# A change to a kernel

A Trainium2 kernel in raw Bass. Each change is traced through the code before it is run; then its result is given, and at the end why.

## The inputs

From the reference program:

~~~python
D_MODEL = 1024
BATCH = 1
SEQ = 256
DEPTH = 2
GRID_W = 64
CTX_LEN = 256
D_MIX = D_MODEL
HEAD_DIM = 64
ATT_W = D_MIX // 2
N_HEADS = ATT_W // HEAD_DIM
N_KV_HEADS = 2
GQA_GROUP = N_HEADS // N_KV_HEADS
KV_W = N_KV_HEADS * HEAD_DIM
CONV_W = D_MIX // 4
FOUR_W = D_MIX - ATT_W - CONV_W
FOUR_HEADS = 4
FOUR_HEAD_DIM = FOUR_W // FOUR_HEADS
CONV_K = 31
WINDOW = 128
BLOCK = 128
ROPE_BASE = 10000.0
EPS = 1e-6
NEG_INF = -1e30
SPLITS = (ATT_W, KV_W, KV_W, ATT_W, CONV_W, CONV_W, CONV_W, FOUR_W, FOUR_W)
IN_W = ATT_W + 2 * KV_W + ATT_W + 3 * CONV_W + 2 * FOUR_W
DEPTH_2 = 1
ROPE_THETA = 10000.0
RMS_EPS = 1e-6
Q_BLOCK = 128
A_HEADS = 8
A_KV_HEADS = 2
IDX_HEADS = 4
IDX_DIM = 64
TOPK_MAX = 256
B_PATTERNS = ((128, 1), (512, 4), (2048, 16))
B_N_GROUPS = 3
B_HEADS = 8
MEM_LEN = 256
M_HEADS = 4
M_HEAD_DIM = 128
BRANCH_WIDTH = 512
N_BRANCHES = 3
MOE_GROUPS = 4
EXPERTS_PER_GROUP = 4
N_EXPERTS = 16
MOE_TOPK = 2
EXPERT_HIDDEN = 512
IN_WIDTH = 6212
def setup_inputs(seed=0):
    out = dict(first_inputs(seed))
    for name, value in second_inputs(seed + 1).items():
        if name != "x":
            out[name + "_2"] = value
    return out
def setup_inputs(seed=0):
    import zlib
    import numpy as np
    out = dict(_drawn_inputs(seed))
    spreads = {}
    factors = {'attn_sink': 8.0,
     'conv_b': 3.333,
     'conv_ln_g': 4.75,
     'conv_ln_b': 3.989,
     'b_four': 4.503,
     'g_mem_2': 8.0,
     'b_gate_2': 2.725,
     'b_group_2': 29.84,
     'b_sub_2': 43.792,
     'g_final_2': 7.774,
     'g_ffn_2': 6.942}
    for name, (base, spread) in spreads.items():
        noise = np.random.default_rng([zlib.crc32(name.encode()), seed]).standard_normal(out[name].shape)
        drawn = base * np.exp(spread * noise) if base else spread * noise
        out[name] = jnp.asarray(drawn.astype(out[name].dtype))
    for name, factor in factors.items():
        out[name] = (out[name] * factor).astype(out[name].dtype)
    return out
~~~

## The kernel

This version passes the check below. Parts that the changes do not touch are left out, as marked.

~~~python
from contextlib import ExitStack
import numpy as np
import concourse.bass as bass
from concourse import mybir
ALU = mybir.AluOpType
ACT = mybir.ActivationFunctionType
AX = mybir.AxisListType
F32 = mybir.dt.float32
P = 128
D = 1024
KT = D // P
SEQ = 256
# ... lines 13 to 34 left out
GATES = IN1 - len(FIRST1)
FIRST_PAIRED = (4 + FIRST1.index(KK)) // 2
PER_STEP = (2, 4)
GATE_STEPS = (1, 3, 7, 10, 13, 16, 40, 42)
EARLY = len(GATE_STEPS)
LAG = {"l0": 2, "l1": 2, "abm": 2}
HELD = 6
# ... lines 42 to 58 stand in the diff
NORM_ORDER = (((0, 1),), ((0,), (1,)))
PAIRED = ((KK, QQ), (QQ + 1, QQ + 2), (QQ + 3, GF))
QUARTER = 4 * P
LO_HI = (slice(0, QUARTER), slice(QUARTER, 2 * QUARTER))
# ... lines 63 to 69 stand in the diff
V_PART, V_READ = B_PART + 14 * len(COUPLES), B_READ + 10 * len(COUPLES)
V_ADDED, V_WEIGHTS = B_ADDED + 6 * len(COUPLES), B_WEIGHTS + 8 * len(COUPLES)
# ... lines 72 to 78 left out
N_HEAD_BLOCKS = DEPTH * (ADA + IN1 + KT) - 4 * ADA_BLOCKS + IN2 + 8 + ADA + 12 + KT
FIRST_OUT = (4 + len(FIRST1) + sum(n if what == "gate" else 4 * n for what, _, _, n in SEQUENCE if what == "ada") + GATES) // 2
FIRST_OUT = (FIRST_OUT, FIRST_OUT + (KT + 2 + IN1) // 2)
FILL_UNIT = [(4 + len(FIRST1)) // 2 + sum(1 if f[0] == "gate" else 2 * f[3] for f in SEQUENCE[:SEQUENCE.index(("gate", x, 0, 7))])
             for x in range(GATE_PAIRS)]
# ... lines 84 to 133 left out
def constants():
# ... lines 135 to 149 left out
    def rope(c, table, half, pos_of):
        d = i % 32
        freq = f(10000.0) ** (-np.arange(half, dtype=f) / f(half))
        ang = (pos_of[d // half][:, tok].astype(f) * freq[d % half][:, None]).astype(f)
# ... lines 154 to 178 left out
def build(nc, w_stream, ada_in, x_in, mem_in, cols_in, wfour_in, wsmall_in, c0_in, c1_in, c2_in, slots_in, mv_kept, mem_kept, slots, rows, out):
    ctx = ExitStack()
    with ctx:
# ... lines 182 to 187 left out
        H = sb("H", [P, 2, KT, SEQ])
        PR = sb("PR", [P, 2 * IN1, SEQ])
# ... lines 190 to 204 left out
        SQ = sb("SQ", [P, 2, 512])
# ... lines 206 to 219 left out
        CM = sb("CM", [P, TT, N_EXP])
# ... lines 221 to 248 left out
        E1 = PR.rearrange("p t n -> p (t n)")
        TK = E1[:, 0:2048].rearrange("p (t n) -> p t n", t=TT)
        TE = E1[:, 2048:3072].rearrange("p (k n) -> p k n", k=KT)
        SG = E1[:, 3072:3584]
        HT = c0[:, C0["ones_d"][0]:C0["tri"][1]].rearrange("p (k n) -> p k n", k=4)
        YS = E1[:, 4608:5632]
        SEL = E1[:, 5632:5888].rearrange("p (t n) -> p t n", t=TT)
        PX = E1[:, 5888:5888 + TT * EC].rearrange("p (t n) -> p t n", t=TT)
        MK1 = E1[:, 6032:6064].rearrange("p (t n) -> p t n", t=TT)
        CN = E1[:, 6064:6072]
# ... lines 259 to 263 left out
        S_IN = [[E1[:, a + QUARTER * q:a + QUARTER * (q + 1)] for q in range(3)] for a in (6144, 7680)]
        S_IN.append([E1[:, 512 * t:512 * (t + 1)] for t in (VV, FU, FU + 1)])
        H0 = H[:, 0, :, :].rearrange("p k n -> p (k n)")
        spare = [E1[:, QUARTER * q:QUARTER * (q + 1)] for q in (FU, FU + 1)] + [NB[:, QUARTER * q:QUARTER * (q + 1)] for q in range(4)]
        spare += [H0[:, QUARTER * q:QUARTER * (q + 1)] for q in range(4)]
# ... lines 269 to 276 stand in the diff
        T_OUT = [T_OUT, [YB[:, k:k + 4, 1, a:a + P] for k in (0, 4) for a in (0, P)]]
        spare = [P1[:, t:t + 2, 1, :] for t in (0, 2, QQ, QQ + 2, FU, GA, GA + 2, GA + 4)]
# ... lines 279 to 286 left out
        M_S = [[E1[:, 512 * (3 * x + q):512 * (3 * x + q + 1)] for q in range(3)] for x in range(2)]
# ... lines 288 to 292 left out
        B_Z = SQ[:, 0, 0:SEQ].rearrange("p (x n) -> p x n", x=2)
        G_Z = SQ[:, 0, 0:SEQ].rearrange("p (x n) -> p x n", x=2)
        V_Z = SQ[:, 1, :].rearrange("p (b n) -> p b n", b=2)
        RF = {}
# ... lines 297 to 306 left out
        sc = ctx.enter_context(nc.psum_tensor("sc", [P, 2, 1024], F32))
        Y1, X0, H1 = (x.rearrange("p k n -> p (k n)") for x in (Y, X[:, 0, :, :], H[:, 1, :, :]))
        ASIDE = {
            0: UN[:, 0:2048], 1: UN[:, 2048:4096], 2: SP[:, 0:2048], 3: SP[:, 2048:4096], 4: SP[:, 4096:6144],
            5: E1[:, 6144:8192], 6: E1[:, 8192:10240], 7: CW[:, 0:2048], 8: CW[:, 2048:4096], 9: MORE[:, 0:2048], 10: X1[:, 0:2048],
            11: Y1[:, 0:2048], 12: Y1[:, 2048:4096], 19: H1[:, 0:2048], 21: X0[:, 0:2048]}
        SPLIT = {20: (NB[:, 1024:2048], SQ.rearrange("p b n -> p (b n)")), SPLIT_PLACE: (E1[:, 3584:4608], NB[:, 0:1024])}
        split_in = {n: sem(f"split_in{n}") for n in SPLIT}
        aside_in = {n: sem(f"aside_in{n}") for n in ASIDE}
        ADA0 = [x.rearrange("p (k n) -> p k n", n=512) for x in (
            Y1[:, 0:2048], Y1[:, 2048:4096], *(E1[:, a:a + 2048] for a in range(0, 10240, 2048)), MORE[:, 0:2048])]
        ada_landed = [sem(f"ada_landed{b}") for b in range(ADA_BLOCKS)]
# ... lines 319 to 338 left out
        aux_ready, aux_taken = sem("aux_ready"), sem("aux_taken")
        scores_ready, scores_taken = sem("scores_ready"), sem("scores_taken")
        bias_ready, probs_ready, sink_in = (sem(n) for n in ("bias_ready", "probs_ready", "sink_in"))
        fill_ready, fill_taken, gates_act, gated = (sem(n) for n in ("fill_ready", "fill_taken", "gates_act", "gated"))
        probs_scaled, gates_in = sem("probs_scaled"), sem("gates_in")
        silu_c, sinks_ready, pads_ready = sem("silu_c"), sem("sinks_ready"), sem("pads_ready")
        sq_ready, sq_added = sem("sq_ready"), sem("sq_added")
# ... lines 346 to 348 left out
        weights_mixed, tokens_mixed, half_in = (sem(n) for n in ("weights_mixed", "tokens_mixed", "half_in"))
        quarter_made, quarter_read, quarter_added = (sem(n) for n in ("quarter_made", "quarter_read", "quarter_added"))
# ... lines 351 to 356 left out
        four_ready, four_taken = sem("four_ready"), sem("four_taken")
# ... lines 358 to 488 left out
        turn = {}
# ... lines 490 to 493 left out
        def _(pe):
            mm, tr = nc.tensor.matmul, nc.tensor.transpose
            at = {"lin": 0, "aux": 0, "block": 0, "sq": 0, "owed": 0, "open": 0}
            def lin_bank(key=None):
# ... lines 498 to 501 left out
                if key is not None:
                    turn[key] = n
                return lin[n % 2]
            def aux_bank(key=None):
# ... lines 506 to 509 left out
                if key is not None:
                    turn[key] = n
# ... lines 512 to 552 left out
            def paired_in(n):
                w, (s1, s2, s4) = unit_of_pair(), S_IN[n]
                lo, hi = LO_HI
                t1, t3, t2, t4 = T_IN
                alpha, beta, gamma = in_banks(n)
                if n < 2:
                    pe.wait_ge(open_taken, n + 1)
                    pe.wait_ge(aux_taken, at["aux"])
                    pe.wait_ge(fill_taken, ADA_BLOCKS)
# ... lines 562 to 580 left out
            def paired_out(first_p):
# ... lines 582 to 587 left out
                for p in couple:
# ... lines 589 to 592 left out
                    else:
                        pe.wait_ge(gated, KT * layer + 2)
                        pe.wait_ge(fill_taken, ADA_BLOCKS + len(FILLS[0]) + layer * len(FILLS[1]))
                        if layer == 0:
                            pe.wait_ge(quarter_added, F_ADDED + 7 * GATE_PAIRS)
# ... lines 598 to 608 left out
                for p in couple:
                    pe.wait_ge(tokens_mixed, OUT_TOKENS + 4 * layer + 1)
                    pe.wait_ge(weights_mixed, 4 * (OUT_MIX + p) + 1)
# ... lines 612 to 615 left out
                for p in couple:
                    pe.wait_ge(quarter_read, OUT_READ + out_at(p, 1))
                    pe.wait_ge(weights_mixed, 4 * (OUT_MIX + p) + 3)
                    pe.wait_ge(tokens_mixed, OUT_TOKENS + 4 * layer + 3)
# ... lines 620 to 623 left out
                for p in couple:
                    pe.wait_ge(quarter_read, OUT_READ + out_at(p, 5))
                    pe.wait_ge(weights_mixed, 4 * (OUT_MIX + p) + 4)
                    quarter(out_banks(p)[2], S_OUT[p][2], second[:, 0:4, :], start=False).then_inc(quarter_made, 1)
                for p in couple:
                    pe.wait_ge(quarter_read, OUT_READ + out_at(p, 7))
                    pe.wait_ge(tokens_mixed, OUT_TOKENS + 4 * layer + 4)
# ... lines 631 to 633 left out
            def gate_quarter(x, q):
                n, (lo, hi), (s1, s2, s4), (t1, t3, t2, t4) = 7 * x + q, LO_HI, S_FILL, T_FILL
                if q == 0:
# ... lines 637 to 648 stand in the diff
                    m = quarter(fill_bank(q), w[:, 0, lo], H[:, 0, 0:4, :])
                if q == 1:
                    m = quarter(fill_bank(q), w[:, 0, hi], H[:, 0, 4:8, :])
                if q == 2:
                    pe.wait_ge(weights_mixed, 4 * (F_MIX + x) + 1)
                    pe.wait_ge(tokens_mixed, F_TOKENS + 1)
                    m = quarter(fill_bank(q), s1, t1)
                if q == 3:
# ... lines 657 to 663 stand in the diff
                    m = quarter(fill_bank(q), s4, H[:, 1, 4:8, :])
                if q == 6:
# ... lines 666 to 668 left out
            def fill(layer, i):
                ns = 2 - layer
                step = FILL_STEPS[layer][i] if i < len(FILL_STEPS[layer]) else None
                if layer == 0 and step and step[0] == "gate":
# ... lines 673 to 684 stand in the diff
                        if k0 == 0:
                            filling["w"] = block_of_weights()
                        for k in range(k0, k0 + PER_STEP[layer]):
                            m = mm(bank[:, 0:ns * SEQ], filling["w"][:, k, :], H[:, 0:ns, k, :],
# ... lines 689 to 700 stand in the diff
                pe.wait_ge(sq_added, (KT - 1) * at["sq"])
                for x, bank in enumerate(banks):
# ... lines 703 to 714 left out
            def ada_step(bank, k0):
                used_up = at["owed"]
                w = [block_of_weights().rearrange("p k m -> p (k m)") for _ in range(ADA_BLOCKS)]
# ... lines 718 to 724 stand in the diff
            def ada_turned(chunk, rows):
                bank = aux_bank(("mod", chunk))
                for c in range(4):
                    m = tr(bank[:, c * P:(c + 1) * P], rows[:, c * P:(c + 1) * P], t0("ident"))
                m.then_inc(aux_ready, 1)
# ... lines 730 to 733 left out
            def token_tiles(key, tiles, after_all=None):
                w = [unit_of_weights() for _ in range(2)]
                for n, (src, tt, width) in enumerate(tiles):
                    bank = lin_bank((*key, n))
                    last = after_all is None and n == len(tiles) - 1
                    for k in range(KT):
                        m = mm(bank[:, 0:width], src[:, k, tt * P:(tt + 1) * P], w[k // 4][:, k % 4, 0:width],
                               start=k == 0, stop=k == KT - 1)
                        if last and k == 3:
                            m.then_inc(unit_free, 1)
                        elif k < KT - 1:
# ... lines 745 to 754 left out
            def turn_tile(key, n_done, v, n):
                pe.wait_ge(lin_taken, n_done + 1)
                bank = aux_bank(("turn", key))
                for j in range(n):
                    m = tr(bank[:, j * P:(j + 1) * P], SQ[:, v % 2, j * P:(j + 1) * P], t0("ident"))
                m.then_inc(aux_ready, 1)
            def attention(name, between):
                items, lag = STAGES[name], LAG[name]
                n_pairs = len(items) // 2
                for p in range(n_pairs + lag + 1):
# ... lines 765 to 792 left out
                    for q in valued(name, p, n_pairs, lag):
# ... lines 794 to 803 left out
                        m.then_inc(aux_ready, 1)
# ... lines 805 to 814 left out
            def ada_block(b):
                bank = sc[:, b % 2, 512:1024]
                if b >= 2:
                    pe.wait_ge(fill_taken, b - 1)
# ... lines 819 to 822 left out
                m.then_inc(fill_ready, 1)
            def ada_folded(b):
                bank = aux_bank(("mod", 0, b))
                pe.wait_ge(fill_taken, b + 1)
# ... lines 827 to 830 left out
                m.then_inc(aux_ready, 1)
# ... lines 832 to 854 left out
            w4 = [block_of_weights() for _ in range(4)]
            pe.wait_ge(first_root, 2)
            for b in range(ADA_BLOCKS):
                for t in range(4):
# ... lines 859 to 861 left out
                    if b == ADA_BLOCKS - 1:
                        m.then_inc(lin_ready if t < 2 else open_ready, 1)
                    elif t == 1:
                        ada_block(b + 1)
                    elif t == 2:
                        ada_folded(b + 1)
            for layer in range(DEPTH):
                L = f"l{layer}"
                ns = 2 if layer == 0 else 1
                for t in TILES1[4:] if layer == 0 else TILES1:
# ... lines 872 to 888 left out
                    if layer == 0 and t in sum(PAIRED, ()):
                        if t in (p[0] for p in PAIRED):
                            paired_in([p[0] for p in PAIRED].index(t))
# ... lines 892 to 897 left out
                pe.wait_ge(lin_taken, turn[L, "tok", 3] + 1)
# ... lines 899 to 908 left out
                m.then_inc(aux_ready, 1)
                pe.wait_ge(lin_taken, turn[L, "dft", ns - 1] + 1)
                for t in range(2):
# ... lines 912 to 917 left out
                    m.then_inc(aux_ready, 1)
                pe.wait_ge(conv_sq, layer + 1)
                bank = lin_bank((L, "var"))
                for t in range(2):
                    m = mm(bank[:, 0:n], t0("ones_c"), SQ[:, t, 0:n], start=t == 0, stop=t == 1)
                m.then_inc(lin_ready, 1)
                pe.wait_ge(roped, 5 * (layer + 1))
                pe.wait_ge(open_taken, 2)
                if layer:
# ... lines 927 to 932 stand in the diff
            def sixteenth(dst, left, right, start=True):
                for i in range(4):
# ... lines 935 to 938 left out
            def paired_values(g):
                lo, hi = (unit_of_weights() for _ in range(2))
# ... lines 941 to 1000 left out
            for t in range(IN2):
# ... lines 1002 to 1005 left out
                if t in COUPLES:
                    paired_queries(COUPLES.index(t))
# ... lines 1008 to 1012 left out
                if t == AV + 13:
                    pe.wait_ge(quarter_read, V_READ + 5 * 3)
                    pe.wait_ge(quarter_added, V_ADDED + 3 * 3)
                    turn_tile(("in2", AV), turn["in2", AV], 0, TT)
                if t == BQ:
# ... lines 1018 to 1021 left out
                    m.then_inc(aux_ready, 1)
# ... lines 1023 to 1036 left out
            pe.wait_ge(aux_taken, turn["turn", ("in2", AV)] + 1)
            pe.wait_ge(idx_mask, 1)
            def paired_gates(c):
# ... lines 1040 to 1044 left out
                for x in range(2):
                    assert at["block"] // UNIT == gate_unit(c, x)
                    w[x] = unit_of_pair()
                    if c == 0 and x == 0:
                        pe.wait_ge(scores_taken, scored_first["abm"] + len(STAGES["abm"]))
                        pe.wait_ge(fill_taken, GATES_FROM + EARLY)
# ... lines 1051 to 1079 left out
            def early_gate(i):
                if i in GATE_STEPS:
                    n = GATES_FROM + GATE_STEPS.index(i)
                    pe.wait_ge(fill_taken, n - 1)
                    product(sc[:, n % 2, 512:512 + SEQ], lambda k: H[:, 0, k, :]).then_inc(fill_ready, 1)
# ... lines 1085 to 1087 left out
            for mp in range(4):
# ... lines 1089 to 1093 left out
                for b in range(3):
                    w = block_of_weights()
                    for i in range(2):
# ... lines 1097 to 1101 left out
                        m.then_inc(aux_ready, 1)
# ... lines 1103 to 1149 left out
            for t in range(4, KT):
                pe.wait_ge(quarter_read, M_READ + m_at(t % 2, 2))
                bank = aux_bank(("out2", t))
                product(bank[:, 0:SEQ], lambda k: H[:, 1, k, :]).then_inc(aux_ready, 1)
# ... lines 1154 to 1157 left out
            pe.wait_ge(aux_taken, turn["out2", KT - 2] + 1)
# ... lines 1159 to 1165 left out
            for tt in range(TT):
                if tt:
                    pe.wait_ge(aux_taken, turn["out2", KT - 1] + 1)
# ... lines 1169 to 1173 left out
            pe.wait_ge(aux_taken, turn["out2", KT - 1] + 1)
# ... lines 1175 to 1188 left out
            mm(bank[:, 16:32], one, MK1[:, 0, :], start=False, stop=True).then_inc(aux_ready, 1)
# ... lines 1190 to 1192 left out
            m.then_inc(aux_ready, 1)
            residual(1)
            turn["residual"] = at["lin"]
            pe.wait_ge(aux_taken, turn["places"] + 1)
# ... lines 1197 to 1286 left out
        def _(sp):
# ... lines 1288 to 1293 left out
            for n, half in enumerate((slice(0, KT // 2), slice(KT // 2, KT))):
                sp.dma_start(X[:, :, half, :], x_in[:, :, half, :]).then_inc(x_in_s[n], 16)
# ... lines 1296 to 1303 left out
            full = turn["prefetch"] // SLOTS
# ... lines 1305 to 1308 left out
            for u in range(SLOTS * full, turn["prefetch"]):
                sp.wait_ge(unit_free, u - SLOTS + 1)
                load(u, u % SLOTS)
            sp.wait_ge(aux_ready, V_TURN[first["abm"] + len(STAGES["abm"]) - 1] + 1)
            for n in range(RING_AT - 8):
                sp.dma_start(ASIDE[n], w_stream[BASE + n].rearrange("p b n -> p (b n)")).then_inc(aside_in[n], 16)
            for u in range(turn["prefetch"], gate_unit(2, 2)):
# ... lines 1316 to 1322 left out
            def load_expert(u, n, halves=(0, 1)):
                w, landed, _ = place_of(n)
                src = w_stream[u] if isinstance(u, int) else w_stream[bass.ds(u, 1)].rearrange("u p b n -> (u p) b n")
                if isinstance(w, tuple):
                    for half in halves:
                        sp.dma_start(w[half], src[:, half, :]).then_inc(landed, 16)
                    return
                sp.dma_start(w.rearrange("p (b n) -> p b n", b=UNIT), src).then_inc(landed, 16)
            sp.wait_ge(aux_ready, turn["branch", KT - 1, 2] + 1)
# ... lines 1332 to 1340 left out
            sp.wait_ge(aux_ready, turn["out2", KT - 1] + 1)
# ... lines 1342 to 1344 left out
            sp.wait_ge(lin_ready, turn["residual"])
# ... lines 1346 to 1368 left out
        def _(act):
# ... lines 1370 to 1394 left out
            def squared_all(src, ns, ready, between={}):
                warm_up(ACT.Sqrt)
                for k in range(KT):
# ... lines 1398 to 1402 left out
                    elif k == 0 and at["sq"]:
                        act.wait_ge(sq_added, (KT - 1) * at["sq"])
                    fn(SQ[:, k % 2, 0:ns * SEQ], src(k), ACT.Square).then_inc(sq_ready, 1)
# ... lines 1406 to 1412 left out
            def attention(name, between):
# ... lines 1414 to 1416 left out
                for p in range(n_pairs + lag + 1):
                    between(2 * p)
                    for x in range(2):
                        if lag <= p < n_pairs + lag:
                            i = 2 * (p - lag) + x
                            it, g = items[i], first[name] + i
                            if g >= TURNED:
                                act.wait_ge(aux_ready, V_TURN[g - TURNED] + 1)
# ... lines 1425 to 1438 left out
                               accum_out=ST[:, n, 2:3]).then_inc(probs_ready, 1)
                    between(2 * p + 1)
# ... lines 1441 to 1451 stand in the diff
                        fn(SQ[:, x - 1, :], bank, ACT.Copy).then_inc(fill_taken, 1)
                    else:
                        ns = 2 - layer
                        fn(P1[:, GA + x, 0:ns, :], bank[:, 0:ns * SEQ], ACT.Copy).then_inc(fill_taken, 1)
# ... lines 1456 to 1469 left out
            def ada_block(b):
                act.wait_ge(fill_ready, b + 1)
                fn(S1[:, b, 1:513], sc[:, b % 2, 512:1024], ACT.Copy).then_inc(fill_taken, 1)
# ... lines 1473 to 1476 left out
            for b in range(ADA_BLOCKS):
# ... lines 1478 to 1481 left out
                if b < ADA_BLOCKS - 1:
# ... lines 1483 to 1497 left out
            def paired_in(n):
                t, u = PAIRED[n]
                alpha, _, gamma = in_banks(n)
# ... lines 1501 to 1517 left out
            for layer in range(DEPTH):
                L = f"l{layer}"
                ns = 2 if layer == 0 else 1
                if layer == 1:
                    squares(L, lambda k: X[:, 0:2, FINAL[k], :], 2, lambda k: act.wait_ge(quarter_read, OUT_READ + out_final(FINAL[k])))
                    act.wait_ge(gains_ready, 2)
                    for i, (k, s) in enumerate((k, s) for streams in NORM_ORDER[1] for k in range(KT) for s in streams):
                        act.wait_ge(normed[L], i + 1)
                        fn(H[:, s, k, :], H[:, s, k, :], ACT.Identity, bias=MOD[:, 1, k, s:s + 1],
                           scale=GS[:, k, s:s + 1]).then_inc(shifted[L], 1)
                if layer == 1:
                    copied_keys(0)
                    for t in (CB, CB + 1):
                        take()
                        act.wait_ge(lin_taken, turn[L, t] + 1)
                        fn(P1[:, t, 0, :], P1[:, t, 0, :], ACT.Sigmoid).then_inc(glu_gates, 1)
                for t in TILES1[2:] if layer == 1 else TILES1:
# ... lines 1535 to 1552 left out
                    if layer == 0 and t == GF:
                        for l in range(DEPTH):
                            act.wait_ge(four_ready, l + 1)
                            fn(WF[:, l, 0, :, :].rearrange("p f n -> p (f n)"), sc[:, l, 512:1024], ACT.Copy).then_inc(four_taken, 1)
# ... lines 1557 to 1561 left out
                    if layer == 0 and t in sum(PAIRED, ()):
                        if t in (p[0] for p in PAIRED):
                            paired_in([p[0] for p in PAIRED].index(t))
# ... lines 1565 to 1577 left out
                def between(i):
# ... lines 1579 to 1581 left out
                    if i == 2 * (len(STAGES[L]) // 2):
                        act.wait_ge(fill_taken, ADA_BLOCKS + len(FILLS[0]) + layer * len(FILLS[1]))
                    for k in gate_steps.get(i, ()):
                        if k == 4 and layer == 0:
                            act.wait_ge(quarter_added, F_ADDED + 7 * GATE_PAIRS)
# ... lines 1587 to 1595 left out
            act.wait_ge(aux_ready, V_TURN[first["l1"] + len(STAGES["l1"]) - 1] + 1)
# ... lines 1597 to 1599 left out
            for k in range(KT):
# ... lines 1601 to 1603 left out
                elif k == 0:
                    act.wait_ge(sq_added, (KT - 1) * at["sq"])
                t = FINAL[k]
                fn(SQ[:, k % 2, 0:SEQ], X[:, 0, t, :], ACT.Square, scale=GG[:, 1, t:t + 1])
                fn(SQ[:, k % 2, SEQ:512], X[:, 0, t, :], ACT.Square).then_inc(sq_ready, 1)
# ... lines 1609 to 1613 left out
            for t in range(IN2):
                if t == AV:
                    fn(SQ[:, 0, 0:SEQ], take()[:, 0:SEQ], ACT.Copy).then_inc(lin_taken, 1)
                elif BV <= t < BV + 12:
                    if t % 4 == 0:
                        g = (t - BV) // 4
                        alpha, _, gamma = v_banks(g)
# ... lines 1621 to 1633 left out
                elif t in COUPLES:
                    c = COUPLES.index(t)
# ... lines 1636 to 1638 left out
                    act.wait_ge(lin_taken, turn["in2", t - 1] + 1)
# ... lines 1640 to 1658 left out
                elif any(a < t < a + 4 for a in COUPLES):
                    continue
                else:
# ... lines 1662 to 1670 left out
                    if t - 4 in COUPLES:
                        c = COUPLES.index(t - 4)
# ... lines 1673 to 1678 left out
            def early_gate(i):
                if i in GATE_STEPS:
                    n = GATES_FROM + GATE_STEPS.index(i)
                    act.wait_ge(fill_ready, n + 1)
                    fn(GT(*divmod(n - GATES_FROM, 3)), sc[:, n % 2, 512:512 + SEQ], ACT.Copy).then_inc(fill_taken, 1)
# ... lines 1684 to 1687 left out
            act.wait_ge(fill_taken, GATES_FROM + EARLY)
# ... lines 1689 to 1719 left out
            for k in range(KT):
# ... lines 1721 to 1723 left out
                else:
                    act.wait_ge(aux_taken, turn["out2", t] + 1)
                if k >= 2:
                    act.wait_ge(sq_added, (KT - 1) * at["sq"] + max(1, k - 2))
                fn(SQ[:, k % 2, 0:SEQ], X[:, 0, t, :], ACT.Square).then_inc(sq_ready, 1)
# ... lines 1729 to 1737 left out
            for tt in range(TT):
                for half in range(2):
                    fn(XT[:, tt, half * 512:(half + 1) * 512], take()[:, :], ACT.Copy).then_inc(lin_taken, 1)
# ... lines 1741 to 1745 left out
            def gathered(n, halves=(0, 1)):
                for half in halves:
                    act.wait_ge(e_gathered, 2 * n + half + 1)
                    fn(TE[:, 4 * half:4 * half + 4, :].rearrange("p k n -> p (k n)"), sc[:, 0, half * 512:(half + 1) * 512],
                       ACT.Copy).then_inc(e_te_in, 1)
            gathered(0)
            def experts(i, last=False):
                act.wait_ge(e_first, i + 1)
                fn(SG, lin[0][:, :], ACT.Silu).then_inc(e_silu, 1)
                if not last:
# ... lines 1756 to 1758 left out
                if not last:
# ... lines 1760 to 1765 left out
            experts(last_pair, last=True)
# ... lines 1767 to 1769 left out
            for half in range(2):
                for tt in range(TT):
                    n, c = half * TT + tt, slice(half * 512, half * 512 + 512)
                    act.wait_ge(summed, n + 1)
                    fn(YG[half][:, tt * 512:(tt + 1) * 512], XT[:, tt, c], ACT.Square, accum_out=SS[:, half, tt:tt + 1]).then_inc(squared, 1)
# ... lines 1775 to 1783 left out
        def _(pool):
# ... lines 1785 to 1799 left out
            for n in range(len(PAIRED)):
                pool.wait_ge(fill_ready, 3 if n == 0 else 4)
                if n == 0:
                    pool.wait_ge(normed["l0"], 4 * 3)
                    pool.wait_ge(shifted_x, 2 * 3)
                else:
# ... lines 1806 to 1820 stand in the diff
                    if g in mixed_before:
                        x = mixed_before[g]
                        pool.wait_ge(quarter_made, F_PART + 7 * x - 1)
                        mixed(F_MIX + x, FILL_UNIT[x], *LO_HI, S_FILL)
# ... lines 1825 to 1833 left out
                for n in range(4):
                    if n == 2:
                        pool.wait_ge(tokens_mixed, OUT_TOKENS + 4 * layer + 4)
                    mixed(OUT_MIX + 4 * layer + n, FIRST_OUT[layer] + n, *LO_HI[::-1], S_OUT[4 * layer + n])
# ... lines 1838 to 1863 left out
        def _(dve):
# ... lines 1865 to 1870 left out
            def after(n):
                dve.wait_ge(dve_step, n)
            def take(key=None):
                n = at["aux"]
                assert key is None or turn[key] == n, (key, turn[key], n)
                at["aux"] += 1
                dve.wait_ge(aux_ready, n + 1)
                return aux[n % 2]
            def add_squares(ks, ns, total=SA):
                for k in ks:
# ... lines 1881 to 1887 left out
                    v.tensor_tensor(total[:, c], total[:, c] if k > 1 else SQ[:, 0, c], SQ[:, k % 2, c], ALU.add).then_inc(sq_added, 1)
                    if k == KT - 1:
                        at["sq"] += 1
            def norm_both(layer):
                L = f"l{layer}"
                for streams in NORM_ORDER[layer]:
                    dve.wait_ge(lin_taken, turn[f"norm{streams[-1]}"] + 1)
# ... lines 1895 to 1897 left out
                    after(step(v.reciprocal(RI[:, c], RS[:, c])))
# ... lines 1899 to 1903 left out
            def modulation(chunk):
                bank = take(("mod", chunk)).rearrange("p (c j s) -> p c j s", c=4, j=ADA_BLOCKS)
                tiles = slice(16 * chunk, 16 * (chunk + 1))
                for s in range(2):
                    ins = v.tensor_tensor(MODF[:, tiles, s].rearrange("p (j c) -> p c j", c=4), bank[:, :, :, s],
                                          col("b_ada0", 16 * chunk, 16).rearrange("p (j c) -> p c j", c=4), ALU.add)
                ins.then_inc(aux_taken, 1)
                dve.wait_ge(aux_taken, at["aux"])
            def modulation_of(b):
                two = [P, 2, 2]
                bank = take(("mod", 0, b))[:, 0:8].rearrange("p (j s) -> p j s", s=2)
# ... lines 1915 to 1928 left out
            def rope(key, x, cos, sin, halves=False, turned=None):
# ... lines 1930 to 1933 left out
                elif key is None:
                    dve.wait_ge(half_in, ropes[0])
                else:
                    dve.wait_ge(lin_taken, turn[key] + 1)
# ... lines 1938 to 1943 left out
                after(n)
                v.tensor_tensor(x, x, RT[0:x.shape[0], b, :], ALU.add).then_inc(roped, 1)
            def attention(name, between=lambda i: None):
                items, lag = STAGES[name], LAG[name]
                n_pairs = len(items) // 2
                def scaled(p):
# ... lines 1950 to 1954 left out
                    for x, g in enumerate((g0, g0 + 1)):
                        after(n - 1 + x)
# ... lines 1957 to 1987 left out
            for layer in range(DEPTH):
# ... lines 1989 to 1991 left out
                if layer == 0:
# ... lines 1993 to 2002 left out
                    for b in range(ADA_BLOCKS):
                        after(n_inverse)
# ... lines 2005 to 2012 left out
                        if b == 0:
# ... lines 2014 to 2016 left out
                            after(inverted)
# ... lines 2018 to 2020 left out
                    dve.wait_ge(shifted_x, KT)
                    v.tensor_tensor(T_IN[0], H[:, 1, 0:4, :], H[:, 0, 0:4, :], ALU.subtract).then_inc(tokens_mixed, 1)
# ... lines 2023 to 2028 stand in the diff
                if layer == 0:
                    dve.wait_ge(open_taken, 2)
                else:
                    for t in (CB, CB + 1):
                        dve.wait_ge(lin_ready, turn[L, t] + 1)
                        v.tensor_copy(P1[:, t, 0, :], lin[turn[L, t] % 2][:, 0:SEQ]).then_inc(lin_taken, 1)
                    dve.wait_ge(glu_gates, 2)
                    dve.wait_ge(lin_taken, turn[L, CA + 1] + 1)
                dve.wait_ge(pads_ready, 1)
# ... lines 2038 to 2047 stand in the diff
                        k, t = taps.pop(0)
                        after(last[t])
# ... lines 2050 to 2055 left out
                        if taps:
                            last[t] = step(ins)
# ... lines 2058 to 2062 left out
                if layer == 0:
                    for q, (t, u) in enumerate(PAIRED):
                        _, beta, gamma = in_banks(q)
# ... lines 2066 to 2088 left out
                ins.then_inc(aux_taken, 1)
                dve.wait_ge(aux_taken, at["aux"])
# ... lines 2091 to 2096 stand in the diff
                    odd = bank[:, ns * (NYQ + 1):n].rearrange("p (s n) -> p s n", s=ns)
                    v.tensor_scalar(y[:, :, 0:NYQ + 1], even, b, None, ALU.add).then_inc(four_even, 1)
# ... lines 2099 to 2102 left out
                def conv_normed():
                    dve.wait_ge(lin_taken, turn[L, "var"] + 1)
                    after(step(v.reciprocal(RI[:, 0:n], RS[:, 0:n])))
# ... lines 2106 to 2108 left out
                def gate_quarter(x, q):
                    n, added = 7 * x + q, F_ADDED + 7 * x
# ... lines 2111 to 2127 left out
                    if q == 5:
                        after(joined_at[0])
# ... lines 2130 to 2132 left out
                joined_at = [0]
                def between(p):
# ... lines 2135 to 2140 stand in the diff
                        modulation(ADA_TURNS[2 * p - 1])
                    n_pairs = len(STAGES[L]) // 2
# ... lines 2143 to 2148 left out
                def gate_by(n_gate):
                    k = MIX_ORDER[n_gate]
                    dve.wait_ge(gates_act, KT * layer + n_gate + 1)
                    if k in (4, 5):
                        dve.wait_ge(conv_act, 2 * layer + k - 3)
# ... lines 2154 to 2160 stand in the diff
                    gate_by(n_gate)
                base, tokens = 4 * layer, OUT_TOKENS + 4 * layer
# ... lines 2163 to 2170 left out
                def joined(p, product, bank, s, t, before=None):
                    dve.wait_ge(quarter_made, OUT_PART + out_at(p, product))
                    if before:
                        dve.wait_ge(quarter_read, OUT_READ + out_at(p, before))
                    x = X[:, 0, t, s * P:(s + 1) * P] if p >= 4 else X[:, s, t, :]
# ... lines 2176 to 2181 stand in the diff
                        joined(base + p, 5, 2, 1, 2 * p + 1)
                    for p in (c, c + 1):
# ... lines 2184 to 2203 left out
            for name, c, dst, gain in (("mix", slice(0, SEQ), H[:, 0], GG[:, 2, :]),
                                       ("fin1", slice(SEQ, 512), X[:, 0], col("final_g", 0, KT))):
                dve.wait_ge(lin_taken, turn[name] + 1)
                after(step(v.reciprocal(RI[:, c], RS[:, c])))
# ... lines 2208 to 2221 left out
            for t in range(IN2):
# ... lines 2223 to 2225 left out
                if t in COUPLES:
                    c = COUPLES.index(t)
# ... lines 2228 to 2250 left out
                elif any(a - 3 < t < a + 4 for a in COUPLES):
                    pass
                elif t in ROPED2:
# ... lines 2254 to 2257 left out
                elif t == AV + 13:
                    v.tensor_copy(AVT[:, :, :], take(("turn", ("in2", AV)))[:, 0:SEQ].rearrange("p (t n) -> p t n", t=TT)).then_inc(aux_taken, 1)
# ... lines 2260 to 2284 left out
                if BV <= t < BV + 12 and t % 4 == 0:
                    g = (t - BV) // 4
                    _, beta, gamma = v_banks(g)
# ... lines 2288 to 2309 left out
                if t == BQ + 1:
                    rounds = []
                    for tt in range(TT):
# ... lines 2313 to 2322 left out
                        after(step(v.tensor_tensor(x, RL[:, 0, 0:w], RL[:, 1, 0:w], ALU.add)))
# ... lines 2324 to 2558 left out
            place, taken, cm = (x.rearrange(flat) for x in (RF["place"], MK1, CM))
# ... lines 2560 to 2586 left out
            def added(half):
                for tt in range(TT):
                    c = slice(half * 512, half * 512 + 512)
                    dve.wait_ge(e_out, half * TT + tt + 1)
                    v.tensor_tensor(XT[:, tt, c], sc[:, tt, c], XT[:, tt, c], ALU.add).then_inc(summed, 1)
            def experts(i, last=False):
# ... lines 2593 to 2600 left out
                if last:
                    dve.wait_ge(e_swt, 1)
                    v.tensor_copy(SWT, sc[:, 1, 0:SEQ]).then_inc(e_swt_in, 1)
                    dve.wait_ge(lin_taken, turn["residual"])
# ... lines 2605 to 2651 left out
def kernel(**inputs):
# ... lines 2653 to 2680 left out
    ada = [ada_of(a["w_ada"], c) for c in range(1, ADA_CHUNKS)]
# ... lines 2682 to 2746 left out
~~~

## The check

Each version is built for the chip and then run in the instruction-level simulator with its race detector on. The run must end, and the outputs must be finite and agree with the reference within bounds. A version can fail by a data race, a semaphore race, a deadlock, NaN or inf, wrong values, a read of memory that it has not written, or a refusal by the build. The simulator fills memory that was never written with NaN and refuses most reads of bytes that still belong to an earlier tile. The race detector takes semaphore waits and drains, with what follows from them, as order. Queue order serves between TensorE's matmuls and transposes, except in the row-tile case below; on another engine it does not order a compute instruction's write after an earlier compute instruction's read, whatever the distance. It also counts as data races, when nothing orders them, two engines on one PSUM bank and 32-partition quadrant, reads included; two matmuls from different row tiles of one tiling mode into one bank and quadrant; and two Pool instructions in which different Q7 cores both read or both write the same 16 partitions, the cores being counted from each operand's start partition. A wait on an engine's compute instruction covers its earlier compute instructions. Most reads of SBUF or PSUM bytes last written under another tensor's name are refused, padding included.

## Change 1, to the kernel above

~~~diff
--- before.py
+++ after.py
@@ -42,17 +42,17 @@
 TURNED = 6
 ADA_BLOCKS = 4
 ADA_CHUNKS = DEPTH * 6 // ADA_BLOCKS
-FILLS = ([("ada", 1), ("ada", 2)], [("gate", t) for t in range(GATES)])
+FILLS = ([("ada", x, half) for x in (1, 2) for half in range(2)], [("gate", t) for t in range(GATES)])
 GATE_PAIRS = GATES // 2
-SEQUENCE = (("gate", 0, 0, 7), ("ada", 1, 0, 4), ("gate", 1, 0, 7), ("ada", 2, 0, 4), ("gate", 2, 0, 7))
+SEQUENCE = (("ada", 1, 0, 2), ("gate", 0, 0, 7), ("ada", 1, 2, 2), ("gate", 1, 0, 7), ("ada", 2, 0, 2), ("gate", 2, 0, 7), ("ada", 2, 2, 2))
 GATES_FROM = ADA_BLOCKS + sum(len(f) for f in FILLS)
 PIECES = ([(what, x, q if what == "gate" else 2 * q) for what, x, a, n in SEQUENCE for q in range(a, a + n)],
           [("gate", t, 4 * q) for t in range(GATES) for q in range(2)])
-FILL_STEPS = ([*PIECES[0][:11], None, *PIECES[0][11:14], None, *PIECES[0][14:26], None, PIECES[0][26], None, *PIECES[0][27:]],
+FILL_STEPS = ([*PIECES[0][:11], None, *PIECES[0][11:14], None, *PIECES[0][14:25], None, *PIECES[0][25:27], None, *PIECES[0][27:]],
               [*PIECES[1][:10], None, None, PIECES[1][10], None, None, None, PIECES[1][11]])
-ADA_TURNS = {13: 1, 25: 2}
+ADA_TURNS = {13: 1}
 def fill_of(layer, what, x):
-    n = ADA_BLOCKS + len(FILLS[0]) * layer + FILLS[layer].index((what, x))
+    n = ADA_BLOCKS + len(FILLS[0]) * layer + FILLS[layer].index((what, *x) if layer == 0 else (what, x))
     if layer:
         return n, n % 2, n - 1
     return n, 1, n
@@ -63,7 +63,7 @@
 FINAL = (0, 2, 1, 3, 4, 6, 5, 7)
 F_PART, F_ADDED, F_MIX, F_TOKENS = 7 * 3, 3 * 3, 3, 4
 OUT_PART, B_PART = F_PART + 7 * GATE_PAIRS, F_PART + 7 * GATE_PAIRS + 7 * 8
-OUT_MIX, OUT_TOKENS = F_MIX + GATE_PAIRS, F_TOKENS + 2
+OUT_MIX, OUT_TOKENS = F_MIX + GATE_PAIRS, F_TOKENS + 3
 OUT_READ, B_READ = 5 * 3, 5 * 3 + 7 * 8
 B_ADDED, B_WEIGHTS, V_TOKENS = F_ADDED + 7 * GATE_PAIRS, 4 * (OUT_MIX + 8), OUT_TOKENS + 4 * 2
 COUPLES = (BQ + 8, BK + 2, BK + 8)
@@ -269,8 +269,9 @@
         spare += [CW[:, N_C1 + QUARTER * q:N_C1 + QUARTER * (q + 1)] for q in range(2)]
         S_OUT = [spare[3 * n:3 * n + 3] for n in range(4)]
         T_IN = Y.rearrange("p t n -> p (t n)").rearrange("p (q k n) -> p q k n", q=4, k=4)
-        T_IN = [*(T_IN[:, q, :, :] for q in range(3)), E1[:, 1024:2048].rearrange("p (k n) -> p k n", k=4)]
-        T_FILL = [E1[:, 0:1024].rearrange("p (k n) -> p k n", k=4), H[:, 1, 0:4, :], T_IN[2], T_IN[3]]
+        T_IN = [T_IN[:, q, :, :] for q in range(4)]
+        T_FILL = [E1[:, 0:1024].rearrange("p (k n) -> p k n", k=4), H[:, 1, 0:4, :], T_IN[2],
+                  E1[:, 1024:2048].rearrange("p (k n) -> p k n", k=4)]
         S_FILL = [E1[:, QUARTER * VV:QUARTER * (VV + 1)], *(CW[:, N_C1 + QUARTER * q:N_C1 + QUARTER * (q + 1)] for q in range(2))]
         T_OUT = SP[:, 4 * 772:].rearrange("p (q k n) -> p q k n", q=3, k=4)
         T_OUT = [FT, *(T_OUT[:, q, :, :] for q in range(3))]
@@ -637,12 +638,10 @@
                     assert at["block"] // UNIT == FILL_UNIT[x]
                     filling["w"] = unit_of_pair()
                 w = filling["w"]
-                if n == 0:
-                    pe.wait_ge(four_taken, 2)
                 if q == 0:
                     pe.wait_ge(quarter_added, F_ADDED + n)
-                if q == 1 and x:
-                    pe.wait_ge(fill_taken, ADA_BLOCKS + x)
+                if q == 1:
+                    pe.wait_ge(fill_taken, ADA_BLOCKS + x + 1)
                 if q >= 2:
                     pe.wait_ge(quarter_added, F_ADDED + n - 1)
                 if q == 0:
@@ -657,7 +656,7 @@
                     pe.wait_ge(weights_mixed, 4 * (F_MIX + x) + 3)
                     m = quarter(fill_bank(q), s2, t2)
                 if q == 4:
-                    pe.wait_ge(tokens_mixed, F_TOKENS + 2)
+                    pe.wait_ge(tokens_mixed, F_TOKENS + 3)
                     m = quarter(fill_bank(q), w[:, 1, lo], t3)
                 if q == 5:
                     pe.wait_ge(weights_mixed, 4 * (F_MIX + x) + 4)
@@ -673,12 +672,14 @@
                     gate_quarter(*step[1:])
                 elif step:
                     what, x, k0 = step
-                    n, b, taken = fill_of(layer, what, x)
+                    n, b, taken = fill_of(layer, what, (x, k0 // 4) if layer == 0 else x)
                     bank = sc[:, b, 512:1024]
-                    if k0 == 0:
+                    if k0 == 0 or layer == 0 and k0 == 4:
                         pe.wait_ge(fill_taken, taken)
-                        if layer == 0:
-                            pe.wait_ge(quarter_added, F_ADDED + 7 * x - 1)
+                        if n == ADA_BLOCKS:
+                            pe.wait_ge(four_taken, 2)
+                        elif layer == 0:
+                            pe.wait_ge(quarter_added, F_ADDED + 7 * (n - ADA_BLOCKS) - 1)
                     if what == "ada":
                         m = ada_step(bank, k0)
                     else:
@@ -689,12 +690,13 @@
                                    start=k == 0, stop=k == KT - 1)
                             if k < KT - 1:
                                 frees(m)
-                    if k0 + PER_STEP[layer] == KT:
+                    if k0 + PER_STEP[layer] == KT or layer == 0 and k0 == 2:
                         m.then_inc(fill_ready, 1)
                 if layer == 0 and i in ADA_TURNS:
-                    c = ADA_TURNS[i]
-                    pe.wait_ge(fill_taken, ADA_BLOCKS + FILLS[0].index(("ada", c)) + 1)
-                    ada_turned(c, SQ[:, c - 1, :])
+                    joined_turned(ADA_TURNS[i])
+            def joined_turned(c):
+                pe.wait_ge(fill_taken, ADA_BLOCKS + FILLS[0].index(("ada", c, 1)) + 1)
+                ada_turned(c, SQ[:, c - 1, :])
             def mean_squares(*names):
                 banks = [lin_bank(name) for name in names]
                 at["sq"] += 1
@@ -718,7 +720,7 @@
                 for k in range(2):
                     for j in range(ADA_BLOCKS):
                         m = mm(bank[32 * j:32 * j + 32, :], SC[:, k0 + k, :], w[2 * (j // 2) + k][:, j % 2 * 512:j % 2 * 512 + 512],
-                               start=k0 + k == 0, stop=k0 + k == KT - 1)
+                               start=(k0 + k) % 4 == 0, stop=(k0 + k) % 4 == 3)
                         if ADA_BLOCKS * k + j < used_up:
                             frees(m)
                 return m
@@ -927,6 +929,8 @@
                     pe.wait_ge(keys_taken, 2)
                 attention(L, lambda i: fill(layer, i))
                 paired_out(4 * layer)
+                if layer == 0:
+                    joined_turned(2)
                 paired_out(4 * layer + 2)
                 memory_keys(layer, lambda: mean_squares(*(("mix", "fin1") if layer else ("norm0", "norm1"))))
             HB = H[:, 0].rearrange("p k (i two) -> p two k i", two=TT)
@@ -1441,11 +1445,10 @@
             def drain(n):
                 return {2 * n + 1: MIX_ORDER[0:2], 2 * n + 3: MIX_ORDER[2:4], 2 * n + 5: MIX_ORDER[4:]}
             def fill(layer, i):
-                if i < len(FILL_STEPS[layer]) and FILL_STEPS[layer][i] and FILL_STEPS[layer][i][2] + PER_STEP[layer] == KT:
-                    what, x, _ = FILL_STEPS[layer][i]
-                    if layer == 0 and what == "gate":
-                        return
-                    n, b, _ = fill_of(layer, what, x)
+                step = FILL_STEPS[layer][i] if i < len(FILL_STEPS[layer]) else None
+                if step and (step[0] == "ada" and step[2] == 2 if layer == 0 else step[2] + PER_STEP[layer] == KT):
+                    what, x, _ = step
+                    n, b, _ = fill_of(layer, what, (x, 0) if layer == 0 else x)
                     act.wait_ge(fill_ready, n + 1)
                     bank = sc[:, b, 512:1024]
                     if what == "ada":
@@ -1806,15 +1809,17 @@
                     pool.wait_ge(tokens_mixed, 4)
                 mixed(n, FIRST_PAIRED + n, *LO_HI, S_IN[n])
             pool.wait_ge(tokens_mixed, F_TOKENS)
+            pool.wait_ge(quarter_added, 1)
             nc.gpsimd.tensor_copy(T_FILL[0], T_IN[0]).then_inc(tokens_mixed, 1)
+            nc.gpsimd.tensor_copy(T_FILL[3], T_IN[3]).then_inc(tokens_mixed, 1)
             pool.wait_ge(quarter_made, F_PART)
             pool.wait_ge(four_ready, 2)
             mixed(F_MIX, FILL_UNIT[0], *LO_HI, S_FILL)
             pool.wait_ge(lin_ready, turn["l0", GF + 1] + 1)
-            pool.wait_ge(tokens_mixed, F_TOKENS + 1)
+            pool.wait_ge(tokens_mixed, F_TOKENS + 2)
             nc.gpsimd.tensor_copy(T_FILL[1], T_IN[1]).then_inc(tokens_mixed, 1)
             pool.wait_ge(sinks_ready, 1)
-            mixed_before = {14: 1, 28: 2}
+            mixed_before = {14: 1, 24: 2}
             for name in ("l0", "l1"):
                 for i, it in enumerate(STAGES[name]):
                     g = first[name] + i
@@ -2023,6 +2028,8 @@
                     dve.wait_ge(tokens_mixed, 1)
                     v.tensor_tensor(T_IN[1], H[:, 1, 4:8, :], H[:, 1, 0:4, :], ALU.subtract).then_inc(tokens_mixed, 1)
                     v.tensor_tensor(T_IN[2], H[:, 1, 4:8, :], T_IN[0], ALU.subtract).then_inc(tokens_mixed, 1)
+                    dve.wait_ge(tokens_mixed, 3)
+                    v.tensor_tensor(T_IN[3], H[:, 0, 4:8, :], T_IN[2], ALU.subtract).then_inc(tokens_mixed, 1)
                 else:
                     gains(1)
                     norm_both(1)
@@ -2038,10 +2045,6 @@
                 last = {}
                 for t in range(2):
                     last[t] = step(v.tensor_tensor(U[:, t, 0:ns, PAD:PAD + SEQ], P1[:, CA + t, 0:ns, :], P1[:, CB + t, 0:ns, :], ALU.mult))
-                if layer == 0:
-                    after(last[1])
-                    dve.wait_ge(tokens_mixed, 3)
-                    v.tensor_tensor(T_IN[3], H[:, 0, 4:8, :], T_IN[2], ALU.subtract).then_inc(tokens_mixed, 1)
                 taps = [(k, t) for k in range(CONV_K) for t in range(2)]
                 def conv(n_taps):
                     for _ in range(min(n_taps, len(taps))):
@@ -2091,6 +2094,8 @@
                 for t in range(2):
                     ins = v.tensor_tensor(SQ[:, t, 0:n].rearrange("p (s n) -> p s n", s=ns), CV[:, t, 0:ns, :], CV[:, t, 0:ns, :], ALU.mult)
                 ins.then_inc(conv_sq, 1)
+                if layer == 0:
+                    dve.wait_ge(tokens_mixed, F_TOKENS + 2)
                 for t in range(2):
                     bank, y, b = take((L, "four", t)), YB[:, 6 + t, 0:ns, :], col(f"b_four{layer}", t)
                     even = bank[:, 0:ns * (NYQ + 1)].rearrange("p (s n) -> p s n", s=ns)
@@ -2135,6 +2140,12 @@
                     for i in (2 * p, 2 * p + 1):
                         if layer == 0 and i < len(FILL_STEPS[0]) and FILL_STEPS[0][i] and FILL_STEPS[0][i][0] == "gate":
                             gate_quarter(*FILL_STEPS[0][i][1:])
+                        if layer == 0 and i < len(FILL_STEPS[0]) and FILL_STEPS[0][i] and FILL_STEPS[0][i][::2] == ("ada", 6):
+                            x = FILL_STEPS[0][i][1]
+                            n, b, _ = fill_of(0, "ada", (x, 1))
+                            dve.wait_ge(fill_ready, n + 1)
+                            dve.wait_ge(fill_taken, n)
+                            v.tensor_tensor(SQ[:, x - 1, :], SQ[:, x - 1, :], sc[:, b, 512:1024], ALU.add).then_inc(fill_taken, 1)
                     if p == 2:
                         conv_normed()
                     if layer == 0 and 2 * p - 1 in ADA_TURNS:
@@ -2154,7 +2165,7 @@
                     branch = CV[:, k - 4, 0:ns, :] if k in (4, 5) else YB[:, k, 0:ns, :]
                     v.tensor_tensor(YB[:, k, 0:ns, :], branch, P1[:, GA + k, 0:ns, :], ALU.mult).then_inc(gated, 1)
                 if layer == 0:
-                    dve.wait_ge(tokens_mixed, F_TOKENS + 2)
+                    dve.wait_ge(tokens_mixed, F_TOKENS + 3)
                 attention(L, between)
                 dve.wait_ge(aux_taken, at["aux"])
                 for n_gate in range(4, KT):
@@ -2176,6 +2187,8 @@
                     v.scalar_tensor_tensor(out=x, in0=out_banks(p)[bank], scalar=MOD[:, p // 4, 2 * KT + t, 0:1] if p >= 4 else MOD[:, 0, 2 * KT + t, s:s + 1],
                                            in1=x, op0=ALU.mult, op1=ALU.add).then_inc(quarter_read, 1)
                 for c in (0, 2):
+                    if c and layer == 0:
+                        modulation(2)
                     for p in (c, c + 1):
                         joined(base + p, 1, 0, 0, 2 * p)
                     for p in (c, c + 1):
~~~

### Trace

1. The diff, hunk by hunk.
 - FILLS, SEQUENCE, FILL_STEPS, ADA_TURNS, `fill_of`: each ada chunk splits into two halves around the gates.
 - OUT_TOKENS becomes F_TOKENS + 3.
 - T_IN[3] moves into Y; T_FILL[3] takes E1[1024:2048].
 - PE `gate_quarter`: the `four_taken` wait leaves, and the `fill_taken` and `tokens_mixed` counts change.
 - PE `fill`: waits and increments are per half; `joined_turned` is added.
 - `ada_step`: start/stop every four k.
 - PE calls `joined_turned(2)` between the two `paired_out` calls of layer 0.
 - ACT `fill`: copies only half 0 into SQ.
 - Pool: a `quarter_added` wait, a copy to T_FILL[3], `mixed_before` 24.
 - DVE: T_IN[3] is made earlier; a wait before the YB writes of "four"; half 1 is added into SQ; a later `modulation(2)`.

2. Schedule by hand. PIECES[0] has 2+7+2+7+2+7+2 = 29 entries, as before. Steps: 0,1 ada1 k0=0,2; 2–8 gate0; 9,10 ada1 k0=4,6; 12–14 and 16–19 gate1; 20,21 ada2 k0=0,2; 22–26 and 28,29 gate2; 31,32 ada2 k0=4,6. FILL_UNIT offsets are 4, 9 and 14, matching four units per half plus one per gate. FIRST_OUT still sums 4*8 = 32. The host packing lines are left out.

3. Do the banks of the fills stay apart? Ada uses `sc[:, 1, 512:1024]`. n=4 waits `fill_taken` 4 and `four_taken` 2. gate0 comes later on the same queue, so the removed wait is still ahead of it. Gate q=1 waits 5, 6, 7 for x = 0, 1, 2, which is the half before it. n=5, 6, 7 wait F_ADDED+6, +13, +20, so quarter 5 of the preceding gate has been added. This closes.

4. `fill_taken` now has two incrementing engines. ACT posts n=4; DVE waits `fill_taken` ≥ 5 before posting n=5; PE waits 6 before n=6, whose `fill_ready` releases ACT; DVE waits 7 before n=7. Layer 1 starts with n=8, waiting only for 7, but PE has already waited for 4+3+1 = 8 in `joined_turned(2)`. No semaphore race here.

5. Accumulation: k 0–3 starts at 0 and stops at 3, and k 4–7 starts at 4. ACT copies the first sum to SQ[:, x-1]; DVE waits `fill_taken` ≥ n, which follows that copy, then adds the second sum. It has one PSUM operand and one SBUF operand, with 4-byte output. Legal, and the sums are right.

6. T_IN[3] now lies in Y's last quarter. DVE waits `tokens_mixed` 3 before reading T_IN[2], so the read after write is ordered. Pool previously learned from `tokens_mixed` 4 that the U multiplies had read the CA/CB tiles. That no longer holds; the replacement is `pool.wait_ge(quarter_added, 1)`. The DVE paired block comes after the U multiplies, so its increment would cover them; the increment lines themselves are left out. The new DVE wait for F_TOKENS+2 keeps the `YB[:, 6 + t]` writes behind Pool's reads of T_IN, and it needs only the earlier `quarter_added`, so no cycle is shown there.

7. Token counts: Pool posts 5 and 6 for the copies and 7 for T_FILL[1]. q=2 needs 5, q=4 needs 7, DVE before attention needs 7, and OUT_TOKENS is 7. These agree.

8. Can ACT hang? At `i == 2 * (len(STAGES[L]) // 2)` ACT waits for `fill_taken` 8, and the last half is PE step 32, added by DVE at p=16. If layer 0 has 16 pairs, ACT stops at i=32 until DVE reaches between(16). Layer 1's last gate is step 16, apparently in the same relative place for PE. The order of DVE's `scaled` against `between` is left out. This stays a possibility and nothing more.

9. How long must SQ[:, 1, :] live? It is written by ACT at step 21, added to by DVE at step 32, and read by PE in `ada_turned(c, SQ[:, c - 1, :])` for c=2. That read used to follow step 25, in the middle of attention. It is now queued after `paired_out(0)`.

10. Who writes SQ[:, 1, :] next? ACT opens layer 1 with `squares(L, ..., lambda k: act.wait_ge(quarter_read, OUT_READ + out_final(FINAL[k])))`, and `fn(SQ[:, k % 2, 0:ns * SEQ], ...)` with ns=2 writes all 512 columns. k=0 writes SQ[:, 0], already transposed at step 13. k=1 writes SQ[:, 1], with FINAL[1] = 2.

11. Is that write behind the transpose? Tile 2 is 2p for p=1, in DVE's couple c=0. The joins of c=0 need only `quarter_made` from `paired_out(0)`; those increments come before the transposes in PE order and say nothing about them. DVE takes the transposed bank in `modulation(2)`, at the start of c=2, after the joins that release tile 2. So a `quarter_read` count for tile 2 does not imply that the transposes ran.

12. Could another ACT wait cover it? The printed `sq_added` wait at k=0 is for the earlier round of squares, before the attention. The count form for k ≥ 2 does not reach k=1. `gains_ready` comes after the squares. ACT's earlier wait for `fill_taken` 8 proves that the sum was written, not that PE read it. Lines inside `squares` and at the end of ACT's layer 0 are left out; the printed lines supply no order. The Trainium skill's architecture overview states that engines run in parallel and synchronise only through semaphores, so PE's read and ACT's write stay unordered.

13. Weighing: the banks, counts and copies of steps 3 to 7 show no fault. The hang of step 8 rests on unseen order. The strongest finding is ACT's layer 1 square at k=1 overwriting SQ[:, 1, :] while PE's delayed transpose of chunk 2 may still read it. Even if the transpose usually runs first, the detector would report it. The forecast is a data race.

Verdict before the run: it fails with a data race (chance of passing: 27 in 100).

### Result

The version failed with a data race.

~~~text
RaceCondition: Single-core race (core 0)
WRITE(SQ) without proper synchronization with prior op READ(SQ) which is PE instruction #681, but this WRITE is only synchronized with PE instructions through #672.
Prior Instruction I-1090 :  PE Matmult wait:S[aux_taken]>=23 out=[dt.float32@aux0_set:[[512, 128], [1, 128]]] in=[dt.float32@c0_set:[[805, 128], [1, 128]], dt.float32@SQ_set+512:[[1024, 128], [1, 128]]] start_tensor_calc=True stop_tensor_calc=True is_transpose=True tile_size=(128, 128) tile_position=(0, 0) 
Current Instruction I-5261 : ACT Activation wait:S[quarter_read]>=27 out=[dt.float32@SQ_set+512:[[1024, 128], [1, 512]]] in=[dt.float32@X_set+512:[[4096, 128], [2048, 2], [1, 256]], 0, 1, 0] func=ActivationFunctionType.Square  update:S[sq_ready]++1
~~~

## Trying a fix

Steps 9 to 12 already found this fault. PE #681 (I-1090) is a transpose of `SQ[:, 1, :]` in `joined_turned(2)`; ACT's I-5261 is the layer 1 square at k=1, whose `quarter_read>=27` orders PE only through #672. ACT needs the `aux_ready` count of those transposes.

~~~diff
--- before.py
+++ after.py
@@ -1523,4 +1523,5 @@
                 ns = 2 if layer == 0 else 1
                 if layer == 1:
+                    act.wait_ge(aux_ready, turn["mod", 2] + 1)
                     squares(L, lambda k: X[:, 0:2, FINAL[k], :], 2, lambda k: act.wait_ge(quarter_read, OUT_READ + out_final(FINAL[k])))
                     act.wait_ge(gains_ready, 2)
~~~

`ada_turned` records `turn["mod", 2]` and puts its increment on the last of the four transposes, so the new wait covers every read of `SQ[:, 1, :]`. PE reaches them after `paired_out(0)` and needs none of ACT's layer 1 work for that, so no cycle appears. The remaining risk is a fault in the later lines, such as bank reuse between the delayed transposes and `paired_out(2)`, whose opening waits are left out. A pass is more likely than not. Chance of passing: 80 in 100.

The patched version passed the check.

The run confirms the cure: the ACT wait puts the squares of layer 1 behind the transposes of chunk 2, and the change stays whole. The patched version was not run on a chip. The wait stands before the square at k=0 too, which writes only `SQ[:, 0]`, so the overlap of that square with the transposes is given up. The forecast's worry about bank reuse before `paired_out(2)` brought no fault.

## Why change 1 failed

A write needs a semaphore chain behind an earlier read of the same bytes on another engine. That rule comes from the check, and the Trainium skill's architecture overview agrees that unsynchronised access to the same memory is a real hazard. In the passing kernel the transposes stood before `paired_out(0)`, so the same `quarter_read` chain covered them. A chip could overwrite SQ before PE reads it; how often it would do so was not tried.

The trace in hindsight. The forecast was right, and steps 9 to 12 decided it. Recounted: 29 pieces, the step placement, `fill_taken` 8, waits +6, +13 and +20, and tokens 5, 6 and 7 all hold. Step 8's doubt about a hang in layer 0 is settled: the failing run reached the squares of layer 1, and the patched version passes. Steps 6, 8 and 12 leaned on left-out lines, those of the paired block, of `scaled`, and of `squares`; the message confirms step 12.

To carry over. When a change delays a read of a shared buffer past instructions whose completion used to release that buffer's next writer, check whether that writer's waits still reach the read at its new place in the queue.
